# Transformer-style block: FFN, pooling and retention mixer, second FFN, final norm

A Trainium2 kernel in Tile, and a series of changes to it. Each change is traced through the code, then its result is given.

Every stage is a generator of (prep, body) steps, and `Flow.run` issues each prep four steps ahead of its body, with queued work popped in between. Products run on TensorE as three matmuls over high and low parts made by `split` or `split_scaled`; `strassen` groups form seven block products in three PSUM banks `a`, `b` and `c`, and `plain` steps accumulate over eight k tiles. ScalarE and VectorE evacuate the banks into SBUF tiles, and `load` moves tiles to and from DRAM spill tiles such as `ret`, `pooled` and `gates`. Each tag has a fixed number of slots (28 `mv`, 9 `t4`, 10 `c2`, 5 `wt`, 4 `raw`, 3 `tl`, 8 `ps`), handed out in the order the code first writes its tiles. Semaphores follow from the recorded accesses to each tile.

## The inputs

The reference program's inputs, by name, type and shape:

~~~text
x: float32 [1, 1024, 1024]
norm_ffn1: float32 [1, 1024]
ffn1_w_in: float32 [1, 1024, 5632]
ffn1_w_out: float32 [1, 2816, 1024]
norm_mix: float32 [1, 1024]
w_in: float32 [1, 1024, 7168]
gate_bias: float32 [1, 2, 1024]
pool_w: float32 [1, 4, 256, 256]
pool_scale: float32 [1, 1024]
w_ret_up: float32 [1, 1024, 1024]
w_pool_up: float32 [1, 1024, 1024]
w_out: float32 [1, 1024, 1024]
norm_ffn2: float32 [1, 1024]
ffn2_w_in: float32 [1, 1024, 5632]
ffn2_w_out: float32 [1, 2816, 1024]
norm_final: float32 [1024]
~~~

## The kernel

This version passes the check below.

~~~python
from collections import deque
from contextlib import ExitStack, contextmanager
from itertools import chain
import numpy as np
import concourse.bass as bass
from concourse import mybir
from concourse._compat import with_exitstack
F32 = mybir.dt.float32
F32R = mybir.dt.float32r
AF = mybir.ActivationFunctionType
ALU = mybir.AluOpType
ADD, SUB, MUL = ALU.add, ALU.subtract, ALU.mult
P = 128
S = 1024
D = 1024
KT = D // P
H = S // 2
DFF = 2816
FT = DFF // P
FH = FT // 2
NH = 4
HD = 256
CHUNK = 64
EPS = 1e-6
V_FFN1, V_MIX, V_FFN2, V_FINAL, V_SCALE, V_B0, V_B1 = (i * KT for i in range(7))
NV = 7 * KT
C_ID, C_ONE, C_CNT, C_KDEC, C_QDEC = 0, P, 2 * P, 2 * P + 64, 2 * P + 80
NC = 2 * P + 96
N_MV, N_T4, N_RAW, N_WT, N_TL, N_C2 = 28, 9, 4, 5, 3, 10
LOOK = 4
class Flow:
    def __init__(self):
        self.back, self.rate = deque(), 2
    def run(self, steps):
        ahead = deque()
        for step in chain(steps, [None] * LOOK):
            if step is not None:
                step[0]()
            ahead.append(step)
            if len(ahead) > LOOK:
                done = ahead.popleft()
                if done is not None:
                    done[1]()
                    self.some(self.rate)
    def some(self, n):
        while n and self.back:
            self.back.popleft()()
            n -= 1
    def until(self, ready):
        while not ready():
            self.back.popleft()()
    def add(self, *work):
        self.back.extend(work)
@with_exitstack
def block_kernel(ctx: ExitStack, tc, x, x_tok, vecs, f1_in, f1_out, w_in, pool_w, w_ret, w_pool, w_o,
                 f2_in, f2_out, rope, decay, consts, out):
    nc = tc.nc
    mm = nc.tensor.matmul
    tt = nc.vector.tensor_tensor
    stt = nc.vector.scalar_tensor_tensor
    act = nc.scalar.activation
    copy = nc.scalar.copy
    soon = tc.high_priority
    flow = Flow()
    cp = ctx.enter_context(tc.tile_pool(name="cp", bufs=1))
    sb = ctx.enter_context(tc.tile_pool(name="sb", bufs=1))
    ps = ctx.enter_context(tc.tile_pool(name="ps", bufs=8, space=bass.MemoryType.PSUM))
    dr = ctx.enter_context(tc.tile_pool(name="dr", bufs=1, space=bass.MemoryType.DRAM))
    def mv(name):
        return sb.tile([P, 2, H], F32R, tag="mv", bufs=N_MV, name=name)
    def wt(name):
        return sb.tile([P, 2, 4, P], F32R, tag="wt", bufs=N_WT, name=name)
    def raw(name):
        return sb.tile([P, S], F32, tag="raw", bufs=N_RAW, name=name)
    def tl(name):
        return sb.tile([P, S], F32, tag="tl", bufs=N_TL, name=name)
    def t4(name):
        return sb.tile([P, S], F32, tag="t4", bufs=N_T4, name=name)
    def c2(name):
        return sb.tile([P, H], F32, tag="c2", bufs=N_C2, name=name)
    def bank(name):
        return ps.tile([P, H], F32, tag="ps", name=name)
    def load(dst, src):
        nc.sync.dma_start(dst, src)
    def spill(name, n, width=S):
        return [dr.tile([P, width], F32, tag=f"{name}{i}", name=f"{name}{i}") for i in range(n)]
    def half(t, j):
        return t[:, j * H : (j + 1) * H]
    def flat(w, j, n=4):
        return w[:, j, :n].rearrange("p a b -> p (a b)")
    def split(hi, lo, src):
        copy(hi, src)
        tt(lo, src, hi.bitcast(F32), SUB)
    def split_scaled(hi, lo, src, by):
        act(hi, src, AF.Copy, scale=by)
        stt(lo, src, by, hi.bitcast(F32), MUL, SUB)
    def operand(src, name):
        m = mv(name)
        split(m[:, 0], m[:, 1], src)
        return m
    def weights(src, name):
        w = wt(name)
        n = src.shape[-1] // P
        split(flat(w, 0, n), flat(w, 1, n), src)
        return w
    def mm3(dst, w, m, start, stop):
        mm(dst, w[0], m[0], start=start, stop=False, skip_group_check=True)
        mm(dst, w[0], m[1], start=False, stop=False, skip_group_check=True)
        mm(dst, w[1], m[0], start=False, stop=stop, skip_group_check=True)
    def parts(m, at=slice(None)):
        return m[:, 0, at], m[:, 1, at]
    vec = cp.tile([P, NV], F32, name="vec")
    neg = cp.tile([P, NV], F32, name="neg")
    cst = cp.tile([P, NC], F32, name="cst")
    load(vec, vecs)
    warm = cp.tile([P, 1], F32, name="warm")
    nc.vector.memset(warm, 1.0)
    act(warm, warm, AF.Square)
    nc.vector.tensor_scalar(neg, vec, -1.0, None, MUL)
    ident, ones = cst[:, C_ID : C_ID + P], cst[:, C_ONE : C_ONE + P]
    def inverse_root(sums, n, name):
        m = sums.shape[-1]
        def st(k):
            return sb.tile([P, 8], F32, tag="st", bufs=10, name=f"{name}{k}")[:, :m]
        v, r0, r1, t = st("v"), st("r0"), st("r1"), st("t")
        nc.vector.tensor_scalar(v, sums, 1.0 / n, EPS, MUL, ADD)
        act(r0, v, AF.Sqrt)
        nc.vector.reciprocal(r1, r0)
        tt(t, r1, r1, MUL)
        tt(t, t, v, MUL)
        nc.vector.tensor_scalar(t, t, -0.5, 1.5, MUL, ADD)
        r = sb.tile([P, 8], F32, tag="rt", bufs=3, name=f"{name}r")[:, :m]
        tt(r, r1, t, MUL)
        return r
    def token_sums(ssq, tiles, name):
        sums = bank(f"{name}sum")
        for k, j in enumerate(tiles):
            mm(sums[:, k : k + 1], ssq[:, j * P : (j + 1) * P], ones[:, :1], start=k == 0, stop=True,
               skip_group_check=True)
        return sums[:, : len(tiles)]
    def spread(r, name):
        n = r.shape[-1]
        b = bank(f"{name}b")[:, : n * P]
        dg = c2(f"{name}dg")[:, : n * P]
        for j in range(n):
            nc.vector.tensor_scalar(dg[:, j * P : (j + 1) * P], ident, r[:, j : j + 1], None, MUL)
        mm(b, ones, dg, start=True, stop=True)
        return b
    class Norm:
        def __init__(self, name):
            self.name, self.ssq, self.seen = name, None, set()
        def square(self, mt, tokens, src):
            if self.ssq is None:
                self.ssq = t4(f"{self.name}ssq")
            dst = self.ssq[:, tokens]
            if tokens.start not in self.seen:
                act(dst, src, AF.Square)
                self.seen.update(range(tokens.start, tokens.stop, HD))
            else:
                q = c2(f"{self.name}q{mt}_{tokens.start}")[:, : tokens.stop - tokens.start]
                act(q, src, AF.Square)
                tt(dst, dst, q, ADD)
    class Next(Norm):
        def __init__(self, name, gain, keep=None):
            super().__init__(name)
            self.gain, self.keep = gain, keep
            self.M, self.tiles, self.t1s, self.rb = {}, {}, {}, None
        def quarter(self, mt, tokens, tile):
            src = tile[:, tokens]
            self.tiles[mt, tokens.start // H] = src
            if self.keep is not None:
                load(self.keep[mt][:, tokens], src)
            self.square(mt, tokens, src)
        def put(self, n, i, src, by=None):
            m = mv(f"{self.name}{n}{i}")
            if by is None:
                split(m[:, 0], m[:, 1], src)
            else:
                split_scaled(m[:, 0], m[:, 1], src, by)
            self.M[n, i] = m
        def g(self, mt, v=None):
            v = vec if v is None else v
            return v[:, self.gain + mt : self.gain + mt + 1]
        def r11(self, i):
            self.put("R11", i, self.tiles[i, 0], self.g(i))
        def r12(self, i):
            self.put("R12", i, self.tiles[i, 1], self.g(i))
        def r22(self, i):
            R22 = self.tiles[i + 4, 1]
            act(R22, R22, AF.Copy, scale=self.g(i + 4))
        def t2(self, i):
            R11, R12, R22 = self.tiles[i, 0], self.tiles[i, 1], self.tiles[i + 4, 1]
            t1 = self.t1s[i] = c2(f"{self.name}t1{i}")
            tt(t1, R12, R11, SUB)
            stt(R11, t1, self.g(i, neg), R22, MUL, ADD)
            self.put("T2", i, R11)
        def t1(self, i):
            self.put("T1", i, self.t1s.pop(i), self.g(i))
        def t3(self, i):
            R12, R22 = self.tiles[i, 1], self.tiles[i + 4, 1]
            stt(R12, R12, self.g(i, neg), R22, MUL, ADD)
            self.put("T3", i, R12)
        def r21(self, i):
            self.put("R21", i, self.tiles[i + 4, 0], self.g(i + 4))
        def p22(self, i):
            self.put("R22", i, self.tiles[i + 4, 1])
        def t4_(self, i):
            R21, T2 = self.tiles[i + 4, 0], self.tiles[i, 0]
            stt(R21, R21, self.g(i + 4), T2, MUL, SUB)
            self.put("T4", i, R21)
        def work(self, *steps):
            for f in steps:
                for i in range(4):
                    flow.add(lambda f=f, i=i: f(i))
        def stats(self, sums=None):
            def go():
                r = inverse_root(sums if sums is not None else token_sums(self.ssq, range(8), self.name), D, self.name)
                self.r_tok = r
                rb = t4(f"{self.name}rb")
                for q in range(2):
                    copy(half(rb, q), spread(r[:, 4 * q : 4 * q + 4], f"{self.name}{q}"))
                self.rb = rb
            flow.add(go)
        def operand(self, n, i):
            flow.until(lambda: (n, i) in self.M)
            return self.M[n, i]
        def rms(self):
            flow.until(lambda: self.rb is not None)
            return self.rb
    def strassen(nx, wa, wb, name, evac, end):
        t = {}
        def blocks():
            ra, rb = raw(f"{name}ra"), raw(f"{name}rb")
            load(ra, wa)
            load(rb, wb)
            t.update(L11=half(ra, 0), L12=half(ra, 1), L21=half(rb, 0), L22=half(rb, 1))
        def combine(n, a, b, op):
            t[n] = c2(f"{name}{n}")
            tt(t[n], t[a], t[b], op)
        def prep_w(n):
            def go():
                if n == "L11":
                    blocks()
                elif n == "S2":
                    combine("S1", "L21", "L22", ADD)
                    combine("S2", "S1", "L11", SUB)
                elif n == "S3":
                    combine("S3", "L11", "L21", SUB)
                elif n == "S4":
                    combine("S4", "L12", "S2", SUB)
                t["w", n] = weights(t[n], f"{name}w{n}")
            return go
        def prod(dst, w, m, start, stop):
            for i in range(4):
                mm3(t[dst], parts(t["w", w], i), parts(nx.operand(m, i)), start and i == 0, stop and i == 3)
        def u(n):
            t[n] = c2(f"{name}{n}")
            return t[n]
        def b1():
            t["a"] = bank(f"{name}a")
            prod("a", "L11", "R11", True, False)
            with soon():
                copy(u("p1"), t["a"])
        def b6():
            t["b"] = bank(f"{name}b")
            prod("b", "S2", "T2", True, False)
            with soon():
                tt(u("u2"), t["b"], t["p1"], ADD)
        def b5():
            t["c"] = bank(f"{name}c")
            prod("c", "S1", "T1", True, False)
        def b7():
            prod("b", "S3", "T3", False, False)
            with soon():
                tt(u("u3"), t["b"], t["p1"], ADD)
                evac((1, 1), t["c"], t["u3"])
        def b2():
            prod("a", "L12", "R21", False, True)
            with soon():
                evac((0, 0), t["a"], None)
        def b3():
            prod("c", "S4", "R22", False, True)
            with soon():
                evac((0, 1), t["c"], t["u2"])
        def b4():
            prod("b", "L22", "T4", False, True)
            with soon():
                evac((1, 0), t["b"], t["p1"])
            end()
        return [(prep_w("L11"), b1), (prep_w("S2"), b6), (prep_w("S1"), b5), (prep_w("S3"), b7),
                (prep_w("L12"), b2), (prep_w("S4"), b3), (prep_w("L22"), b4)]
    def in_turn(groups, order=range(7), first=2):
        groups = list(groups)
        steps = [g() for g in groups[:first]]
        for n in order:
            for g in steps:
                yield g[n]
        for g in groups[first:]:
            yield from g()
    def plain(M, nk, src, name, evac):
        t = {}
        for q in range(0, nk, 4):
            def prep(q=q):
                if q == 0:
                    t["raw"] = raw(f"{name}raw")
                    load(t["raw"][:, : nk * P], src)
                t[q] = weights(t["raw"][:, q * P : (q + 4) * P], f"{name}w{q}")
            def body(q=q):
                if q == 0:
                    t["dst"] = [bank(f"{name}d{j}") for j in range(2)]
                for i in range(4):
                    w = parts(t[q], i)
                    m = [parts(M(q + i)[j]) for j in range(2)]
                    first, final = q + i == 0, q + i == nk - 1
                    for j in range(2):
                        mm(t["dst"][j], w[0], m[j][0], start=first, stop=False)
                        mm(t["dst"][j], w[0], m[j][1], start=False, stop=False)
                    for j in range(2):
                        mm(t["dst"][j], w[1], m[j][0], start=False, stop=final)
                if q + 4 == nk:
                    evac(t["dst"])
            yield prep, body
    def ffn_in(nx, w, ops, name, start=None):
        R, T, B, T4 = ops
        hid = {}
        def group(g):
            gate_up = []
            def evac(which, in0, in1):
                if not gate_up:
                    new = tl if start and g == 0 else t4
                    gate_up.extend((new(f"{name}g{g}"), new(f"{name}u{g}")))
                tile, j = which
                dst = half(gate_up[tile], j)
                if in1 is not None:
                    tt(dst, in0, in1, ADD)
                elif nx.rb is not None:
                    tt(dst, in0, half(nx.rb, j), MUL)
                    return
                else:
                    copy(dst, in0)
                flow.add(lambda: tt(dst, dst, half(nx.rms(), j), MUL))
            def end():
                gate, up = gate_up
                def swish():
                    act(gate, gate, AF.Silu)
                def times(j):
                    tt(half(up, j), half(gate, j), half(up, j), MUL)
                flow.add(swish, lambda: times(0), lambda: times(1))
                hid[g] = up
                k = g % FH
                if g < FH:
                    return
                lo, hi, e = hid.pop(k), up, {}
                R11, R12, R21, R22 = half(lo, 0), half(lo, 1), half(hi, 0), half(hi, 1)
                def w1():
                    e["n"], e["m"] = t4(f"{name}n{k}"), c2(f"{name}m{k}")
                    tt(half(e["n"], 0), R12, R11, SUB)
                    tt(half(e["n"], 1), R22, R12, SUB)
                    load(B[k], e["n"])
                def w2():
                    tt(R12, R22, half(e["n"], 0), SUB)
                    load(R[k], lo)
                    load(T[k], hi)
                def w3():
                    tt(e["m"], R21, R12, SUB)
                    load(T4[k], e["m"])
                    done.add(k)
                flow.add(w1, w2, w3)
            if start and g == 0:
                return plain_group(nx, start, f"{name}{g}_", evac, end)
            return lambda: strassen(nx, w[g, 0], w[g, 1], f"{name}{g}_", evac, end)
        done = ops_done[name] = set()
        order = [g for k in range(FH) for g in (k, k + FH)]
        if start:
            return chain(group(0), in_turn((group(g) for g in order[1:]), (0, 4, 1, 2, 3, 5, 6)))
        return in_turn(group(g) for g in order)
    def plain_group(nx, blocks, name, evac, end):
        t, w = {}, {}
        def step(o, i, j):
            def prep():
                if j == 0:
                    w[o, i] = weights(blocks[2 * o + i], f"{name}w{o}{i}")
            def body():
                if i == 0:
                    t[o] = bank(f"{name}{o}{j}")
                for k in range(4):
                    mm3(t[o], parts(w[o, i], k), parts(nx.operand(("R11", "R12", "R21", "R22")[2 * i + j], k)),
                        i == 0 and k == 0, i == 1 and k == 3)
                if i == 1:
                    evac((o, j), t[o], None)
                    if (o, j) == (1, 1):
                        end()
            return prep, body
        return [step(o, i, j) for j in range(2) for i in range(2) for o in range(2)]
    ops_done = {}
    def ffn_out(ops, ready, w, res, name, sink, end, final=False):
        R, T, B, T4 = ops
        t, acc = {}, {}
        S1, S2, S3 = {}, {}, {}
        def kept(store, n, k):
            if k % 2 == 0:
                store[k // 2] = sb.tile([P, S], F32, tag="mv", bufs=N_MV, name=f"{name}{n}{k}")
            return half(store[k // 2], k % 2)
        def both(key, k, src):
            if k % 2 == 0:
                t[key] = (tl if key[0] != "L" else raw)(f"{name}{key}{k}")
                n = min(2, FH - k)
                for z in range(n):
                    load(half(t[key], z), src(k + z))
            return half(t[key], k % 2)
        def p1(k):
            flow.until(lambda: k in ready)
            r = tl(f"{name}r{k}")
            load(r, R[k])
            ra = raw(f"{name}ra{k}")
            load(ra, w[k, :, :S])
            if k == 6:
                for mt in range(KT):
                    acc[mt] = t4(f"{name}acc{mt}")
                    load(acc[mt], res[mt])
            t["x"] = half(ra, 0), half(ra, 1), both("L22a", k, lambda z: w[z, :, 2 * H : 3 * H])
            t["r"] = r
            return half(ra, 0), half(r, 0)
        def p6(k):
            L11, L21, L22 = t["x"]
            s1, s2, s3 = kept(S1, "s1", k), kept(S2, "s2", k), kept(S3, "s3", k)
            tt(s1, L21, L22, ADD)
            tt(s2, s1, L11, SUB)
            tt(s3, L11, L21, SUB)
            return s2, half(t["r"], 1)
        def p2(k):
            r = tl(f"{name}q{k}")
            load(half(r, 0), T[k][:, :H])
            load(half(r, 1), B[k][:, H:])
            t["r"] = r
            L12, s2 = both("L12", k, lambda z: w[z, :, 3 * H :]), half(S2[k // 2], k % 2)
            tt(s2, L12, s2, SUB)
            return L12, half(r, 0)
        def p7(k):
            return half(S3[k // 2], k % 2), half(t["r"], 1)
        def p5(k):
            return half(S1[k // 2], k % 2), both("T1", k, lambda z: B[z][:, :H])
        def p3(k):
            return half(S2[k // 2], k % 2), both("R22", k, lambda z: T[z][:, H:])
        def p4(k):
            return both("L22", k, lambda z: w[z, :, 2 * H : 3 * H]), both("T4", k, lambda z: T4[z])
        bk = {}
        def step(n, f, k, where, start, after):
            o = {}
            def prep():
                L, X = f(k)
                o["w"] = weights(L, f"{name}{n}w{k}")
                o["m"] = operand(X, f"{name}{n}m{k}")
            def body():
                if start and k == 0:
                    for i in range(4):
                        bk[where, i] = bank(f"{name}{n}{where}{i}")
                for i in range(4):
                    mm3(bk[where, i], parts(o["w"], i), parts(o["m"]), start and k == 0, k == FH - 1)
                    if k == FH - 1:
                        after(i)
            return prep, body
        def quarter(mt, j):
            return half(acc[mt], j)
        def onto(mt, j, where, i, last=True):
            q = quarter(mt, j)
            with soon():
                stt(q, bk[where, i], 0.5, q, MUL, ADD)
            if last:
                flow.add(lambda: sink(mt, slice(j * H, (j + 1) * H), acc[mt]))
        def after1(i):
            h = c2(f"{name}p1{i}")
            with soon():
                act(h, bk["a", i], AF.Copy, scale=0.5)
                tt(quarter(i, 1), quarter(i, 1), h, ADD)
            def rest():
                for j in (1, 0):
                    tt(quarter(i + 4, j), quarter(i + 4, j), h, ADD)
            flow.add(rest)
        def after6(i):
            onto(i, 1, "b", i, False)
        def after2(i):
            onto(i, 0, "a", i)
        def after7(i):
            onto(i + 4, 1, "b", i, False)
        def after5(i):
            onto(i + 4, 1, "a", i)
        def after3(i):
            onto(i, 1, "a", i)
            if i == 3:
                end(0)
        def after4(i):
            onto(i + 4, 0, "b", i)
            if i == 3:
                end(1)
        for k in range(FH):
            yield step("p1", p1, k, "a", True, after1)
            yield step("p6", p6, k, "b", True, after6)
        for k in range(FH):
            yield step("p2", p2, k, "a", False, after2)
            yield step("p7", p7, k, "b", False, after7)
        for k in range(FH):
            yield step("p5", p5, k, "a", True, after5)
        for k in range(FH):
            yield step("p3", p3, k, "a", False, after3)
        if not final:
            for k in range(FH):
                yield step("p4", p4, k, "b", False, after4)
            return
        L, X = {}, {}
        def part(i, z):
            tokens = slice(z * HD, (z + 1) * HD)
            q = acc[i + 4][:, tokens]
            with soon():
                stt(q, bk["b", i][:, tokens], 0.5, q, MUL, ADD)
            flow.add(lambda: sink(i + 4, tokens, acc[i + 4]))
            if i == 3:
                end(1 + z)
        def near(k):
            def prep():
                l, r = p4(k)
                L[k], X[k] = (operand(v, f"{name}p4{n}{k}") for v, n in ((l, "w"), (r, "m")))
            def body():
                flow.rate = 1
                for i in range(4):
                    mm3(bk["b", i][:, :HD], parts(L[k], slice(i * P, (i + 1) * P)), parts(X[k], slice(0, HD)), False,
                        k == FH - 1)
                    if k == FH - 1:
                        part(i, 0)
            return prep, body
        def far(i):
            def body():
                flow.rate = 6
                for k in range(FH):
                    mm3(bk["b", i][:, HD:], parts(L[k], slice(i * P, (i + 1) * P)), parts(X[k], slice(HD, H)), False,
                        k == FH - 1)
                part(i, 1)
            return (lambda: None), body
        for k in range(FH):
            yield near(k)
        for i in range(4):
            yield far(i)
    first = Next("n1", V_FFN1)
    xt = {mt: t4(f"x{mt}") for mt in range(KT)}
    ra, rb = raw("ra"), raw("rb")
    lead = half(ra, 0), half(ra, 1), half(rb, 0), half(rb, 1)
    def quarters(j, mts):
        for mt in mts:
            first.tiles[mt, j] = half(xt[mt], j)
            load(first.tiles[mt, j], x[mt, :, j * H : (j + 1) * H])
    load(lead[0], f1_in[0, 0, :, :H])
    quarters(0, range(4))
    load(lead[2], f1_in[0, 1, :, :H])
    load(lead[1], f1_in[0, 0, :, H:])
    quarters(0, range(4, 8))
    load(lead[3], f1_in[0, 1, :, H:])
    quarters(1, range(4))
    quarters(1, range(4, 8))
    load(cst, consts)
    first.work(first.r11, first.r21, first.r12, first.r22, first.p22, first.t2, first.t1, first.t3, first.t4_)
    x_sums = sb.tile([P, 8], F32, tag="ss", bufs=2, name="x_sums")
    def x_square(t):
        r = tl(f"xs{t}")
        load(r, x_tok[t])
        act(r, r, AF.Square, accum_out=x_sums[:, t : t + 1])
    for t in range(8):
        flow.add(lambda t=t: x_square(t))
    first.stats(x_sums)
    ops1 = spill("r", FH), spill("t", FH), spill("b", FH), spill("m", FH, H)
    h1, h2 = spill("h1", KT), spill("h2", KT)
    qs, ks, vs, gs, pooled = (spill(n, KT) for n in ("q", "k", "v", "g", "p"))
    gates = spill("gt", 2 * KT)
    pm, ret = spill("pm", KT), spill("ret", KT)
    def ffn1():
        yield from ffn_in(first, f1_in, ops1, "a", lead)
        yield from ffn_out(ops1, ops_done["a"], f1_out, x, "b", mix.quarter, end1)
    mix = Next("n2", V_MIX, h1)
    def end_of(nx):
        def end(part):
            if part == 0:
                nx.work(nx.r11, nx.r22, nx.t2, nx.t1, nx.t3, nx.p22)
            else:
                nx.work(nx.r21, nx.t4_)
                nx.stats()
        return end
    end1 = end_of(mix)
    tab, stored = {}, set()
    def await_stored(*names):
        flow.until(lambda: stored.issuperset(names))
    def rotary_tables():
        for n, z in (("cos", 0), ("sin", 1)):
            raw_t = tl(f"{n}raw")
            load(raw_t, rope[z])
            tab[n] = t4(n)
            tt(tab[n], raw_t, mix.rms(), MUL)
    def project(kind, n):
        at = {"q": 0, "k": KT, "v": 2 * KT, "g": 3 * KT, "p": 4 * KT, "t": 5 * KT}[kind] + 2 * n
        name = f"{kind}{n}"
        pair = []
        scaled = kind in "gpt"
        def evac(which, in0, in1):
            if not pair:
                pair.extend((t4(f"{name}A"), t4(f"{name}B")))
            tile, j = which
            dst = half(pair[tile], j)
            if in1 is None:
                if scaled:
                    tt(dst, in0, half(mix.rms(), j), MUL)
                else:
                    copy(dst, in0)
                return
            tt(dst, in0, in1, ADD)
            if scaled:
                tt(dst, dst, half(mix.rms(), j), MUL)
        def rotate(j):
            t = {}
            def a():
                if not tab:
                    rotary_tables()
                t["b"], t["c"] = c2(f"{name}b{j}"), c2(f"{name}c{j}")
                t["A"], t["B"] = (half(z, j) for z in pair)
                t["cos"], t["sin"] = half(tab["cos"], j), half(tab["sin"], j)
                tt(t["b"], t["B"], t["sin"], MUL)
                tt(t["c"], t["A"], t["sin"], MUL)
            def b():
                tt(t["A"], t["A"], t["cos"], MUL)
                tt(t["A"], t["A"], t["b"], SUB)
            def c():
                tt(t["B"], t["B"], t["cos"], MUL)
                tt(t["B"], t["B"], t["c"], ADD)
            return a, b, c
        def keep(dst):
            for i, z in enumerate(pair):
                load(dst[2 * n + i], z)
            stored.add(name)
        def swish(i):
            act(pair[i], pair[i], AF.Silu)
            load(gs[2 * n + i], pair[i])
            if i:
                stored.add(name)
        def gate(i):
            z, mt = pair[i], 2 * n + i
            act(z, z, AF.Sigmoid, bias=vec[:, V_B0 + mt : V_B0 + mt + 1])
            load(gates[mt], z)
            if i:
                stored.add(name)
        def window(i):
            win = 2 << n
            t = {}
            def double(step):
                s = t.get("s", pair[i])
                o = t["s"] = t4(f"{name}s{i}_{step}")
                tt(o[:, step:], s[:, step:], s[:, : S - step], ADD)
                copy(o[:, :step], s[:, :step])
            def mean():
                z, s = pair[i], t["s"]
                edge = sb.tile([P, 16], F32, tag="edge", bufs=2, name=f"{name}e{i}")
                tt(edge, s[:, :16], cst[:, C_CNT + 16 * n : C_CNT + 16 * n + 16], MUL)
                tt(edge, edge, z[:, :16], SUB)
                stt(s, s, 1.0 / win, z, MUL, SUB)
                copy(s[:, :16], edge)
                load(pooled[2 * n + i], s)
                if i:
                    stored.add(name)
            return *(lambda b=b: double(1 << b) for b in range(n + 1)), mean
        def end():
            if kind in "qk":
                flow.add(*rotate(0), *rotate(1), lambda: keep(qs if kind == "q" else ks))
                if (kind, n) == heavy[-1]:
                    flow.add(units[0].loads)
            elif kind == "v":
                flow.add(lambda: keep(vs))
            elif kind == "p":
                flow.add(*window(0), *window(1))
            else:
                f = swish if kind == "g" else gate
                flow.add(lambda: f(0), lambda: f(1))
        return lambda: strassen(mix, w_in[at], w_in[at + 1], name, evac, end)
    heavy = [(kind, n) for n in range(4) for kind in "pqk"]
    light = [(kind, n) for kind, m in (("v", 2), ("t", 8), ("g", 4)) for n in range(m)] + [("v", 2), ("v", 3)]
    order = light[:2] + [o for two in zip(heavy, light[2:14]) for o in two] + light[14:]
    def projections():
        for n, step in enumerate(in_turn(project(*o) for o in order)):
            if n == 28:
                flow.rate = 1
            yield step
        flow.rate = 2
    M = {}
    def pool(n):
        Mg, w = {}, []
        def prep():
            await_stored(f"p{n}")
            for i in range(2):
                r = raw(f"pl{n}{i}")
                load(r, pooled[2 * n + i])
                Mg[i] = [operand(half(r, j), f"pl{n}{i}{j}") for j in range(2)]
            r = raw(f"pw{n}")
            load(half(r, 0), pool_w[n])
            w.append(weights(half(r, 0), f"pw{n}"))
        def body():
            for i in range(2):
                mt = 2 * n + i
                dst = [bank(f"px{mt}{j}") for j in range(2)]
                for kt in range(2):
                    for j in range(2):
                        mm3(dst[j], parts(w[0], 2 * kt + i), parts(Mg[kt][j]), kt == 0, kt == 1)
                M[mt] = []
                for j in range(2):
                    m = mv(f"po{mt}{j}")
                    split_scaled(m[:, 0], m[:, 1], dst[j], vec[:, V_SCALE + mt : V_SCALE + mt + 1])
                    M[mt].append(m)
        return prep, body
    def pool_up():
        for mt in range(KT):
            def evac(dst, mt=mt):
                gt = raw(f"pg{mt}")
                await_stored(f"t{(KT + mt) // 2}")
                load(gt, gates[KT + mt])
                for j in range(2):
                    tt(half(gt, j), dst[j], half(gt, j), MUL)
                load(pm[mt], gt)
            yield from plain(M.get, KT, w_pool[mt], f"pu{mt}", evac)
    def fillers():
        for n in range(4):
            yield pool(n)
        yield from pool_up()
    def by_token(get, scale, name):
        slots = []
        for jj in range(2):
            b = bank(f"{name}b{jj}")
            m = mv(f"{name}{jj}")
            for z in range(2):
                for i in range(2):
                    j = 2 * jj + z
                    nc.tensor.transpose(b[:, z * HD + i * P : z * HD + (i + 1) * P], get(i)[:, j * P : (j + 1) * P],
                                        ident)
            for z in range(2):
                sl = slice(z * HD, (z + 1) * HD)
                split_scaled(m[:, 0, sl], m[:, 1, sl], b[:, sl], scale(2 * jj + z))
            slots.append(m)
        return slots
    def col(t, n):
        return t[:, n : n + 1]
    class Unit:
        def __init__(self, h, nh):
            self.h, self.nh, self.name = h, nh, f"{h}{nh}"
        def loads(self):
            await_stored(*(f"{n}{self.h}" for n in "qkv"))
            at = slice(self.nh * H, (self.nh + 1) * H)
            self.src = {}
            for n, spilled in (("v", vs), ("q", qs), ("k", ks)):
                r = self.src[n] = tl(f"{n}{self.name}")
                for i in range(2):
                    load(half(r, i), spilled[2 * self.h + i][:, at])
            if self.nh == 0:
                self.dec = sb.tile([P, H], F32, tag="dec", bufs=1, name=f"dec{self.h}")
                load(self.dec, decay[self.h])
                self.ss = sb.tile([P, 8], F32, tag="ss", bufs=2, name=f"ss{self.h}")
                self.O = {}
        def follow(self, u):
            self.dec, self.ss, self.O, self.state = u.dec, u.ss, u.O, u.state
        def values(self):
            self.V = by_token(lambda i: half(self.src["v"], i), lambda j: col(mix.r_tok, 4 * self.nh + j),
                              f"v{self.name}")
        def keys(self):
            self.kd = by_token(lambda i: half(self.src["k"], i), lambda j: col(cst, C_KDEC + 4 * self.h + j),
                               f"kd{self.h}")
        def operands(self):
            self.Q = [operand(half(self.src["q"], i), f"q{self.name}{i}") for i in range(2)]
            self.K = [operand(half(self.src["k"], i), f"k{self.name}{i}") for i in range(2)]
        def scores(self):
            self.sm = []
            for j in range(4):
                wid = H - j * P
                b = bank(f"s{self.name}{j}")
                for i in range(2):
                    mm3(b[:, :wid], parts(self.K[i], slice(j * P, (j + 1) * P)), parts(self.Q[i], slice(j * P, H)),
                        i == 0, i == 1)
                c = c2(f"sc{self.name}{j}")
                tt(c[:, :wid], b[:, :wid], self.dec[:, :wid], MUL)
                m = sb.tile([P, 2, H], F32R, tag="t4", bufs=N_T4, name=f"sm{self.name}{j}")
                split(m[:, 0, :wid], m[:, 1, :wid], c[:, :wid])
                self.sm.append(m)
        def cell(self, banks, t):
            return banks[t // 2][:, (t % 2) * HD : (t % 2 + 1) * HD]
        def v(self, j, at=None):
            o = (j % 2) * HD
            return parts(self.V[j // 2], slice(o, o + HD))
        def inner(self):
            self.ob = [bank(f"ob{self.name}{z}") for z in range(2)]
            for j in range(4):
                for t in range(j, 4):
                    mm3(self.cell(self.ob, t), parts(self.sm[j], slice((t - j) * P, (t - j + 1) * P)), self.v(j),
                        j == 0 and t % 2 == 0, j == t)
        def across(self):
            if self.nh == 0:
                b = bank(f"st{self.h}")
                for i in range(2):
                    for j in range(4):
                        o = (j % 2) * HD + i * P
                        mm3(b[:, i * HD : (i + 1) * HD], parts(self.kd[j // 2], slice(o, o + P)), self.v(j),
                            i == 0 and j == 0, j == 3)
                self.state = sb.tile([P, 2, H], F32R, tag="t4", bufs=N_T4, name=f"state{self.h}")
                split(self.state[:, 0], self.state[:, 1], b)
            else:
                self.xb = [bank(f"xb{self.h}{z}") for z in range(2)]
                for t in range(4):
                    for i in range(2):
                        mm3(self.cell(self.xb, t), parts(self.Q[i], slice(t * P, (t + 1) * P)),
                            parts(self.state, slice(i * HD, (i + 1) * HD)), i == 0 and t % 2 == 0, i == 1)
        def outputs(self):
            o = self.O[self.nh] = t4(f"o{self.name}")
            tiles = [o[:, t * HD : (t + 1) * HD] for t in range(4)]
            if self.nh == 0:
                for z in range(2):
                    copy(half(o, z), self.ob[z])
            else:
                for t in range(4):
                    act(tiles[t], self.cell(self.xb, t), AF.Copy, scale=col(cst, C_QDEC + 4 * self.h + t))
                for z in range(2):
                    tt(half(o, z), self.ob[z], half(o, z), ADD)
            for t in range(4):
                junk = c2(f"junk{self.name}{t}")
                act(junk[:, :HD], tiles[t], AF.Square, accum_out=col(self.ss, 4 * self.nh + t))
        def normalise(self):
            r = inverse_root(self.ss, HD, f"ir{self.h}")
            for nh in range(2):
                for t in range(4):
                    sl = self.O[nh][:, t * HD : (t + 1) * HD]
                    nc.vector.tensor_scalar(sl, sl, col(r, 4 * nh + t), None, MUL)
        def finish(self):
            for i in range(2):
                await_stored(f"g{self.h}")
                g = tl(f"rg{self.h}{i}")
                load(g, gs[2 * self.h + i])
                for nh in range(2):
                    b = bank(f"ot{self.h}{nh}{i}")
                    for t in range(4):
                        o = t * HD + i * P
                        nc.tensor.transpose(b[:, t * P : (t + 1) * P], self.O[nh][:, o : o + P], ident)
                    tt(half(g, nh), b, half(g, nh), MUL)
                load(ret[2 * self.h + i], g)
    units = [Unit(h, nh) for h in range(NH) for nh in range(2)]
    RET = {}
    def none():
        pass
    def take(kts):
        for kt in kts:
            r = tl(f"ret{kt}")
            load(r, ret[kt])
            RET[kt] = [operand(half(r, j), f"ret{kt}{j}") for j in range(2)]
    def retention():
        filler = fillers()
        def fill(n=1):
            for _ in range(n):
                f = next(filler, None)
                if f is not None:
                    yield f
        yield units[0].operands, units[0].values
        for n, u in enumerate(units):
            after = units[n + 1] if n + 1 < len(units) else None
            def scores(u=u, n=n):
                if u.nh == 1:
                    u.follow(units[n - 1])
                u.scores()
            def rest(u=u, after=after):
                u.inner()
                u.across()
                if after:
                    after.operands()
                u.outputs()
                if u.nh == 1:
                    u.normalise()
            yield none, scores
            if u.nh == 0:
                yield none, u.keys
                if n:
                    yield none, units[n - 1].finish
            yield from fill()
            if after:
                yield after.loads, after.values
            yield none, rest
            yield from fill()
        yield none, lambda: take(range(6))
        yield from fill(2)
        yield none, units[-1].finish
        yield from fill(2)
        yield none, lambda: take((6, 7))
    MG = {}
    def merge():
        for mt in range(KT):
            def evac(dst, mt=mt):
                gt, o = tl(f"rgt{mt}"), tl(f"rpm{mt}")
                load(gt, gates[mt])
                load(o, pm[mt])
                MG[mt] = []
                for j in range(2):
                    tt(half(gt, j), dst[j], half(gt, j), MUL)
                    tt(half(gt, j), half(gt, j), half(o, j), ADD)
                    MG[mt].append(operand(half(gt, j), f"mg{mt}{j}"))
            yield from plain(RET.get, KT, w_ret[mt], f"ru{mt}", evac)
        for mt in (0, 4, 1, 5, 2, 6, 3, 7):
            def evac(dst, mt=mt):
                base, h = tl(f"h1_{mt}"), t4(f"h2_{mt}")
                load(base, h1[mt])
                for j in range(2):
                    tt(half(h, j), dst[j], half(base, j), ADD)
                for j in range(2):
                    flow.add(lambda j=j: ffn2.quarter(mt, slice(j * H, (j + 1) * H), h))
                i = mt - 4
                if i >= 0:
                    flow.add(lambda: ffn2.r11(i), lambda: ffn2.r22(i), lambda: ffn2.t2(i),
                             lambda: ffn2.t1(i))
                if mt == 7:
                    ffn2.work(ffn2.t3)
                    ffn2.stats()
                    ffn2.work(ffn2.r21, ffn2.p22, ffn2.t4_)
            yield from plain(MG.get, KT, w_o[mt], f"wo{mt}", evac)
    ffn2 = Next("n3", V_FFN2, h2)
    ops2 = spill("r2", FH), spill("t2", FH), spill("b2", FH), spill("m2", FH, H)
    class Last(Norm):
        tiles = {}
        def quarter(self, mt, tokens, tile):
            self.tiles[mt] = tile
            self.square(mt, tokens, tile[:, tokens])
        def end(self, part):
            tokens = (slice(H, S), slice(0, HD), slice(HD, H))[part]
            at = {}
            def stats():
                r = inverse_root(token_sums(self.ssq, range(tokens.start // P, tokens.stop // P), f"fin{part}"), D,
                                 f"fin{part}")
                at["b"] = spread(r, f"fin{part}")
            def scale(mt):
                t = self.tiles[mt][:, tokens]
                stt(t, t, vec[:, V_FINAL + mt : V_FINAL + mt + 1], at["b"], MUL, MUL)
                load(out[mt, :, tokens], t)
            flow.add(stats, *(lambda mt=mt: scale(mt) for mt in range(KT)))
    fin = Last("n4")
    flow.run(chain(ffn1(), projections(), retention(), merge(), ffn_in(ffn2, f2_in, ops2, "c"),
                   ffn_out(ops2, ops_done["c"], f2_out, h2, "d", fin.quarter, fin.end, True)))
    flow.some(-1)
def tables():
    f = np.float32
    n = HD // 2
    inv = (f(10000.0) ** (-np.arange(n, dtype=f) / f(n))).astype(f)
    ang = (np.arange(S, dtype=f)[None, :] * inv[:, None]).astype(f)
    rope = np.stack([np.cos(ang), np.sin(ang)]).astype(f)
    m = np.arange(P)[:, None]
    c = np.arange(H)[None, :]
    seen = c // CHUNK >= m // CHUNK
    lg = np.log(1.0 - 2.0 ** (-5.0 - np.arange(NH, dtype=np.float64)))
    decay = np.stack([np.where(seen, np.exp(g * np.abs(c - m)), 0.0) * HD**-0.5 for g in lg]).astype(f)
    consts = np.zeros((P, NC), f)
    consts[:, C_ID : C_ID + P] = np.eye(P)
    consts[:, C_ONE : C_ONE + P] = 1.0
    for w in range(4):
        at = C_CNT + 16 * w
        consts[:, at : at + 16] = 1.0 / np.minimum(np.arange(16) + 1.0, 2.0 * 2**w)
    n = np.arange(P)[:, None] + P * np.arange(4)[None, :]
    for h, g in enumerate(lg):
        consts[:, C_KDEC + 4 * h : C_KDEC + 4 * h + 4] = np.exp(g * (H - 1 - n)) * HD**-0.5
        consts[:, C_QDEC + 4 * h : C_QDEC + 4 * h + 4] = np.exp(g * (n + 1))
    return rope, decay, consts
def lay_out(i):
    def tiles(w):
        k, n = w.shape
        return w.reshape(k // P, P, n // P, P).transpose(2, 1, 0, 3).reshape(n // P, P, k)
    def pairs(w):
        t = tiles(w)
        return np.stack([t[:FT], t[FT:]], axis=1)
    def halves(w):
        t = w.reshape(2, FH, P, 2, H)
        return np.stack([t[0, :, :, 0], t[0, :, :, 1], t[1, :, :, 1], t[1, :, :, 0]], axis=2).reshape(FH, P, 4 * H)
    rope, decay, consts = tables()
    cols = [i["norm_ffn1"], i["norm_mix"], i["norm_ffn2"], i["norm_final"], i["pool_scale"], i["gate_bias"]]
    vecs = np.concatenate([np.asarray(v).reshape(-1, P) for v in cols]).T
    return {
        "x": np.asarray(i["x"]).reshape(S, D).T.reshape(KT, P, S),
        "x_tok": np.asarray(i["x"]).reshape(8, P, D),
        "vecs": vecs,
        "f1_in": pairs(i["ffn1_w_in"][0]),
        "f1_out": halves(i["ffn1_w_out"][0]),
        "w_in": tiles(i["w_in"][0]),
        "pool_w": i["pool_w"][0].reshape(4, 2, P, 2 * P).transpose(0, 2, 1, 3).reshape(4, P, 4 * P),
        "w_ret": tiles(i["w_ret_up"][0]),
        "w_pool": tiles(i["w_pool_up"][0]),
        "w_o": tiles(i["w_out"][0]),
        "f2_in": pairs(i["ffn2_w_in"][0]),
        "f2_out": halves(i["ffn2_w_out"][0]),
        "rope": rope,
        "decay": decay,
        "consts": consts,
    }
def kernel(**inputs):
    import concourse.bacc as bacc
    import concourse.tile as tile
    from concourse.bass_utils import run_bass_kernel_spmd as run
    arrays = {n: np.ascontiguousarray(a) for n, a in lay_out({k: np.asarray(v) for k, v in inputs.items()}).items()}
    nc = bacc.Bacc("TRN2", target_bir_lowering=False, num_devices=1, dynamic_dma_scratch_size=1024)
    args = [nc.dram_tensor(f"in_{n}", a.shape, F32, kind="ExternalInput").ap() for n, a in arrays.items()]
    args.append(nc.dram_tensor("out_0", (KT, P, S), F32, kind="ExternalOutput").ap())
    with tile.TileContext(nc) as tc:
        block_kernel(tc, *args)
    r = run(nc, [{f"in_{n}": a for n, a in arrays.items()}], core_ids=[0])
    return np.ascontiguousarray(r.results[0]["out_0"].reshape(D, S).T).reshape(1, S, D)
~~~

## The check

Each version is built for the chip and then run in the instruction-level simulator with its race detector on. The run must end, and the outputs must be finite and agree with the reference within bounds. A version can fail by a data race (a PSUM bank conflict among them), a semaphore race, a deadlock, NaN or inf, wrong values, a read of memory that it has not written, or a refusal by the build. The simulator fills memory that was never written with NaN and refuses most reads of bytes that still belong to an earlier tile. Tile gives a tile its slot at its first write; tiles of one tag take their slots in the order in which the code first writes them, while other ready work may be reordered; a deadlock over slots is found when the kernel is built.

## Change 1, to the kernel above

~~~diff
--- before.py
+++ after.py
@@ -22,8 +22,8 @@
 HD = 256
 CHUNK = 64
 EPS = 1e-6
-V_FFN1, V_MIX, V_FFN2, V_FINAL, V_SCALE, V_B0, V_B1 = (i * KT for i in range(7))
-NV = 7 * KT
+V_FFN1, V_MIX, V_FFN2, V_FINAL, V_SCALE, V_B0, V_B1, V_ONE = (i * KT for i in range(8))
+NV = 8 * KT
 C_ID, C_ONE, C_CNT, C_KDEC, C_QDEC = 0, P, 2 * P, 2 * P + 64, 2 * P + 80
 NC = 2 * P + 96
 N_MV, N_T4, N_RAW, N_WT, N_TL, N_C2 = 28, 9, 4, 5, 3, 10
@@ -841,14 +841,18 @@
                     tt(half(g, nh), b, half(g, nh), MUL)
                 load(ret[2 * self.h + i], g)
     units = [Unit(h, nh) for h in range(NH) for nh in range(2)]
-    RET = {}
+    up = Next("ru", V_ONE)
     def none():
         pass
     def take(kts):
         for kt in kts:
-            r = tl(f"ret{kt}")
+            r = t4(f"ret{kt}")
             load(r, ret[kt])
-            RET[kt] = [operand(half(r, j), f"ret{kt}{j}") for j in range(2)]
+            up.tiles.update({(kt, j): half(r, j) for j in range(2)})
+        if 7 in kts:
+            up.work(up.r22, up.t2, up.t1, up.t3, up.r21, up.p22, up.t4_)
+        else:
+            up.work(up.r11)
     def retention():
         filler = fillers()
         def fill(n=1):
@@ -874,8 +878,6 @@
             yield none, scores
             if u.nh == 0:
                 yield none, u.keys
-                if n:
-                    yield none, units[n - 1].finish
             yield from fill()
             if after:
                 yield after.loads, after.values
@@ -884,22 +886,44 @@
         yield none, lambda: take(range(6))
         yield from fill(2)
         yield none, units[-1].finish
-        yield from fill(2)
         yield none, lambda: take((6, 7))
+        yield from fill(2 * KT)
     MG = {}
+    def group(i):
+        pair = []
+        name = f"ru{i}"
+        def evac(which, in0, in1):
+            if not pair:
+                pair.extend((t4(f"{name}A"), t4(f"{name}B")))
+            tile, j = which
+            dst = half(pair[tile], j)
+            if in1 is None:
+                copy(dst, in0)
+            else:
+                tt(dst, in0, in1, ADD)
+        def gate(z):
+            mt, t = i + 4 * z, pair[z]
+            g, o = tl(f"rgt{mt}"), tl(f"rpm{mt}")
+            load(g, gates[mt])
+            load(o, pm[mt])
+            for j in range(2):
+                flow.add(lambda j=j: tt(half(t, j), half(t, j), half(g, j), MUL),
+                         lambda j=j: tt(half(t, j), half(t, j), half(o, j), ADD))
+            def put():
+                MG[mt] = [operand(half(t, j), f"mg{mt}{j}") for j in range(2)]
+            flow.add(put)
+        def end():
+            for z in range(2):
+                gate(z)
+        return lambda: strassen(up, w_ret[i], w_ret[i + 4], name, evac, end)
+    PAIRED = (0, 4, 1, 5, 2, 6, 3, 7)
+    def merged(n):
+        mt = PAIRED[n]
+        flow.until(lambda: mt in MG)
+        return MG[mt]
     def merge():
-        for mt in range(KT):
-            def evac(dst, mt=mt):
-                gt, o = tl(f"rgt{mt}"), tl(f"rpm{mt}")
-                load(gt, gates[mt])
-                load(o, pm[mt])
-                MG[mt] = []
-                for j in range(2):
-                    tt(half(gt, j), dst[j], half(gt, j), MUL)
-                    tt(half(gt, j), half(gt, j), half(o, j), ADD)
-                    MG[mt].append(operand(half(gt, j), f"mg{mt}{j}"))
-            yield from plain(RET.get, KT, w_ret[mt], f"ru{mt}", evac)
-        for mt in (0, 4, 1, 5, 2, 6, 3, 7):
+        yield from in_turn(group(i) for i in range(4))
+        for mt in PAIRED:
             def evac(dst, mt=mt):
                 base, h = tl(f"h1_{mt}"), t4(f"h2_{mt}")
                 load(base, h1[mt])
@@ -915,7 +939,7 @@
                     ffn2.work(ffn2.t3)
                     ffn2.stats()
                     ffn2.work(ffn2.r21, ffn2.p22, ffn2.t4_)
-            yield from plain(MG.get, KT, w_o[mt], f"wo{mt}", evac)
+            yield from plain(merged, KT, w_o[mt], f"wo{mt}", evac)
     ffn2 = Next("n3", V_FFN2, h2)
     ops2 = spill("r2", FH), spill("t2", FH), spill("b2", FH), spill("m2", FH, H)
     class Last(Norm):
@@ -972,7 +996,8 @@
         t = w.reshape(2, FH, P, 2, H)
         return np.stack([t[0, :, :, 0], t[0, :, :, 1], t[1, :, :, 1], t[1, :, :, 0]], axis=2).reshape(FH, P, 4 * H)
     rope, decay, consts = tables()
-    cols = [i["norm_ffn1"], i["norm_mix"], i["norm_ffn2"], i["norm_final"], i["pool_scale"], i["gate_bias"]]
+    cols = [i["norm_ffn1"], i["norm_mix"], i["norm_ffn2"], i["norm_final"], i["pool_scale"], i["gate_bias"],
+            np.ones(D, np.float32)]
     vecs = np.concatenate([np.asarray(v).reshape(-1, P) for v in cols]).T
     return {
         "x": np.asarray(i["x"]).reshape(S, D).T.reshape(KT, P, S),
@@ -984,7 +1009,7 @@
         "pool_w": i["pool_w"][0].reshape(4, 2, P, 2 * P).transpose(0, 2, 1, 3).reshape(4, P, 4 * P),
         "w_ret": tiles(i["w_ret_up"][0]),
         "w_pool": tiles(i["w_pool_up"][0]),
-        "w_o": tiles(i["w_out"][0]),
+        "w_o": tiles(i["w_out"][0]).reshape(KT, P, 2, 4, P).transpose(0, 1, 3, 2, 4).reshape(KT, P, D),
         "f2_in": pairs(i["ffn2_w_in"][0]),
         "f2_out": halves(i["ffn2_w_out"][0]),
         "rope": rope,
~~~

The change computes the `w_ret` product with `strassen` groups over a `Next` named `up`, reorders `w_o` to match `PAIRED`, and drops the `units[n - 1].finish` step from the loop in `retention`. Two things are to be checked: whether every `ret` tile that `take` loads has been written by a `finish`, and whether the block order of `w_o` matches the order in which `merged` returns operands.

`finish` stores the mixer result through `load(ret[2 * self.h + i], g)` for `i` in 0 and 1, so one call fills the two tiles of one head. `retention` now calls it in a single place, `yield none, units[-1].finish`. `units` has eight entries and the last has `h` 3, so that call fills `ret[6]` and `ret[7]`. The deleted step served `n` = 2, 4 and 6, which were heads 0, 1 and 2 and therefore `ret[0]` to `ret[5]`.

`take(range(6))` then runs `load(r, ret[kt])` for `kt` 0 to 5. Six of the eight tiles are read with no store in front of them, and `ret[0]` is the first.

The new `w_o` layout puts k tile `i + 4z` at block `2i + z`, giving 0, 4, 1, 5, 2, 6, 3, 7. `merged(n)` returns `MG[PAIRED[n]]` in that same sequence, so this place holds.

The DMA from `ret[0]` copies memory that was never written. On a chip those bytes would be arbitrary as well, and heads 0 to 2 would be missing from the output.

Verdict: it produces NaN or inf.

Result: the version produced NaN or inf.

~~~text
NonfiniteError: ret0_230 has 131072 nan elements, 100%
~~~

## Change 2, to the kernel above

~~~diff
--- before.py
+++ after.py
@@ -372,7 +372,7 @@
         done = ops_done[name] = set()
         order = [g for k in range(FH) for g in (k, k + FH)]
         if start:
-            return chain(group(0), in_turn((group(g) for g in order[1:]), (0, 4, 1, 2, 3, 5, 6)))
+            return chain(group(0), in_turn((group(g) for g in order[1:]), (0, 1, 2, 3, 4, 5, 6)))
         return in_turn(group(g) for g in order)
     def plain_group(nx, blocks, name, evac, end):
         t, w = {}, {}
~~~

The change makes the interleaved `strassen` groups of the first `ffn_in` run their steps in natural order, so `b2` follows `b7` instead of `b1`. Two things are to be checked: whether the ten `c2` slots hold the sums, `p1`, `u2` and `t1` tiles that are live together, and whether banks `a`, `b` and `c` hold the right partial sum at each evacuation.

Ahead of the first `b1`, each of the two groups writes `S1` and `S2`, and `first.t2` writes four `t1` tiles, which is eight `c2` tiles. `weights` on each `S1` and the four `first.t1` calls, two after each `b1`, release six of them while the two `p1` tiles arrive. From there the lasting tiles are `S2`, `p1` and `u2` of both groups, six in all. `S3`, `S4` and `u3` pass through one at a time, and preparing `S4` also ends `S2`. The live count in code order peaks at eight, within ten.

Bank `a` is started by `b1` and copied to `p1`. `b6`, `b5` and `b7` write only `b` and `c`, so `b2` still adds L12·R21 onto the first product before `evac((0, 0)`. `b` is read after `b6`, `b7` and `b4`, and `c` after `b7` and then `b3`, in that sequence.

The Trainium skill's PSUM page says a starting matmul clears written-bits over its own bank. Two groups use six separate banks of eight, so neither group clears another sum.

Verdict: it passes the check.

Result: the version passed the check.

## Change 3, to the kernel above

~~~diff
--- before.py
+++ after.py
@@ -22,8 +22,8 @@
 HD = 256
 CHUNK = 64
 EPS = 1e-6
-V_FFN1, V_MIX, V_FFN2, V_FINAL, V_SCALE, V_B0, V_B1 = (i * KT for i in range(7))
-NV = 7 * KT
+V_FFN1, V_MIX, V_FFN2, V_FINAL, V_SCALE, V_B0, V_B1, V_ONE = (i * KT for i in range(8))
+NV = 8 * KT
 C_ID, C_ONE, C_CNT, C_KDEC, C_QDEC = 0, P, 2 * P, 2 * P + 64, 2 * P + 80
 NC = 2 * P + 96
 N_MV, N_T4, N_RAW, N_WT, N_TL, N_C2 = 28, 9, 4, 5, 3, 10
@@ -841,14 +841,18 @@
                     tt(half(g, nh), b, half(g, nh), MUL)
                 load(ret[2 * self.h + i], g)
     units = [Unit(h, nh) for h in range(NH) for nh in range(2)]
-    RET = {}
+    up = Next("ru", V_ONE)
     def none():
         pass
     def take(kts):
         for kt in kts:
-            r = tl(f"ret{kt}")
+            r = t4(f"ret{kt}")
             load(r, ret[kt])
-            RET[kt] = [operand(half(r, j), f"ret{kt}{j}") for j in range(2)]
+            up.tiles.update({(kt, j): half(r, j) for j in range(2)})
+        if 7 in kts:
+            up.work(up.r22, up.t2, up.t1, up.t3, up.r21, up.p22, up.t4_)
+        else:
+            up.work(up.r11)
     def retention():
         filler = fillers()
         def fill(n=1):
@@ -874,32 +878,55 @@
             yield none, scores
             if u.nh == 0:
                 yield none, u.keys
-                if n:
-                    yield none, units[n - 1].finish
             yield from fill()
             if after:
                 yield after.loads, after.values
             yield none, rest
-            yield from fill()
+            if u.nh == 0 and n:
+                yield none, units[n - 1].finish
+            if n < 3:
+                yield from fill()
         yield none, lambda: take(range(6))
         yield from fill(2)
         yield none, units[-1].finish
-        yield from fill(2)
         yield none, lambda: take((6, 7))
+        yield from fill(2 * KT)
     MG = {}
+    def group(i):
+        pair = []
+        name = f"ru{i}"
+        def evac(which, in0, in1):
+            if not pair:
+                pair.extend((t4(f"{name}A"), t4(f"{name}B")))
+            tile, j = which
+            dst = half(pair[tile], j)
+            if in1 is None:
+                copy(dst, in0)
+            else:
+                tt(dst, in0, in1, ADD)
+        def gate(z):
+            mt, t = i + 4 * z, pair[z]
+            g, o = tl(f"rgt{mt}"), tl(f"rpm{mt}")
+            load(g, gates[mt])
+            load(o, pm[mt])
+            for j in range(2):
+                flow.add(lambda j=j: tt(half(t, j), half(t, j), half(g, j), MUL),
+                         lambda j=j: tt(half(t, j), half(t, j), half(o, j), ADD))
+            def put():
+                MG[mt] = [operand(half(t, j), f"mg{mt}{j}") for j in range(2)]
+            flow.add(put)
+        def end():
+            for z in range(2):
+                gate(z)
+        return lambda: strassen(up, w_ret[i], w_ret[i + 4], name, evac, end)
+    PAIRED = (0, 4, 1, 5, 2, 6, 3, 7)
+    def merged(n):
+        mt = PAIRED[n]
+        flow.until(lambda: mt in MG)
+        return MG[mt]
     def merge():
-        for mt in range(KT):
-            def evac(dst, mt=mt):
-                gt, o = tl(f"rgt{mt}"), tl(f"rpm{mt}")
-                load(gt, gates[mt])
-                load(o, pm[mt])
-                MG[mt] = []
-                for j in range(2):
-                    tt(half(gt, j), dst[j], half(gt, j), MUL)
-                    tt(half(gt, j), half(gt, j), half(o, j), ADD)
-                    MG[mt].append(operand(half(gt, j), f"mg{mt}{j}"))
-            yield from plain(RET.get, KT, w_ret[mt], f"ru{mt}", evac)
-        for mt in (0, 4, 1, 5, 2, 6, 3, 7):
+        yield from in_turn(group(i) for i in range(4))
+        for mt in PAIRED:
             def evac(dst, mt=mt):
                 base, h = tl(f"h1_{mt}"), t4(f"h2_{mt}")
                 load(base, h1[mt])
@@ -915,7 +942,7 @@
                     ffn2.work(ffn2.t3)
                     ffn2.stats()
                     ffn2.work(ffn2.r21, ffn2.p22, ffn2.t4_)
-            yield from plain(MG.get, KT, w_o[mt], f"wo{mt}", evac)
+            yield from plain(merged, KT, w_o[mt], f"wo{mt}", evac)
     ffn2 = Next("n3", V_FFN2, h2)
     ops2 = spill("r2", FH), spill("t2", FH), spill("b2", FH), spill("m2", FH, H)
     class Last(Norm):
@@ -972,7 +999,8 @@
         t = w.reshape(2, FH, P, 2, H)
         return np.stack([t[0, :, :, 0], t[0, :, :, 1], t[1, :, :, 1], t[1, :, :, 0]], axis=2).reshape(FH, P, 4 * H)
     rope, decay, consts = tables()
-    cols = [i["norm_ffn1"], i["norm_mix"], i["norm_ffn2"], i["norm_final"], i["pool_scale"], i["gate_bias"]]
+    cols = [i["norm_ffn1"], i["norm_mix"], i["norm_ffn2"], i["norm_final"], i["pool_scale"], i["gate_bias"],
+            np.ones(D, np.float32)]
     vecs = np.concatenate([np.asarray(v).reshape(-1, P) for v in cols]).T
     return {
         "x": np.asarray(i["x"]).reshape(S, D).T.reshape(KT, P, S),
@@ -984,7 +1012,7 @@
         "pool_w": i["pool_w"][0].reshape(4, 2, P, 2 * P).transpose(0, 2, 1, 3).reshape(4, P, 4 * P),
         "w_ret": tiles(i["w_ret_up"][0]),
         "w_pool": tiles(i["w_pool_up"][0]),
-        "w_o": tiles(i["w_out"][0]),
+        "w_o": tiles(i["w_out"][0]).reshape(KT, P, 2, 4, P).transpose(0, 1, 3, 2, 4).reshape(KT, P, D),
         "f2_in": pairs(i["ffn2_w_in"][0]),
         "f2_out": halves(i["ffn2_w_out"][0]),
         "rope": rope,
~~~

The change computes the `w_ret` product with `strassen` groups over a `Next` named `up`, reorders `w_o` for `PAIRED`, and moves each earlier head's `finish` behind the next `rest`. Two things are to be checked: whether every `ret` tile is written by a `finish` before `take` loads it, and whether the `t4` and `mv` slots can be released in the order the new first writes need.

`finish` fills `ret[2h]` and `ret[2h + 1]`. The step `if u.nh == 0 and n:` fires at `n` = 2, 4 and 6 and calls it for heads 0, 1 and 2, whose `normalise` ran in the preceding unit's `rest`. `take(range(6))` follows the loop, and `units[-1].finish` stands before `take((6, 7))`. Every `ret` load has its store ahead of it.

In code order ahead of a delayed `finish`, `t4` holds at most two old `O` tiles, four `sm`, one state and one new `O`: eight of nine. The two `rg` tiles of `finish` take `tl` slots that `values` and `operands` free without it. `take` then holds six `ret` tiles beside head 3's two `O`; `finish` frees those two before the last two `ret` tiles. The closing reads of `ret` tiles, in `up.work`, write no new `t4` tile.

In `mv`, sixteen `po` tiles plus `R11`, `T2` and `T1` make 28. `T3` and later puts wait for `pool_up`, whose steps write no `mv` tile. The sixteen `MG` operands wait for group 3's matmuls; until then the eight pair tiles of four groups fit nine `t4` slots, so no group waits on `MG`.

Verdict: it passes the check.

Result: the version passed the check.

## Change 4, on top of change 2

~~~diff
--- before.py
+++ after.py
@@ -372,7 +372,7 @@
         done = ops_done[name] = set()
         order = [g for k in range(FH) for g in (k, k + FH)]
         if start:
-            return chain(group(0), in_turn((group(g) for g in order[1:]), (0, 1, 2, 3, 4, 5, 6)))
+            return chain(group(0), in_turn((group(g) for g in order[1:]), (0, 4, 1, 2, 3, 5, 6), 3))
         return in_turn(group(g) for g in order)
     def plain_group(nx, blocks, name, evac, end):
         t, w = {}, {}
~~~

The change restores the step order that runs `b2` straight after `b1` and passes 3 as `first`, so `in_turn` interleaves three `strassen` groups in the first `ffn_in`. Two things are to be checked: whether the eight `ps` banks cover the accumulators that three groups hold open, and whether the four `raw` slots can serve the `ra` and `rb` tiles of three groups at once.

With step 4 second, each of the three groups runs `b2` directly after the round of `b1`, and `evac((0, 0)` empties `a` before any `b6` opens `b`. Three groups therefore hold three `a` banks, then three `b` and three `c`: six of eight. The banks suffice.

`order[1:]` begins 11, 1, 12, and `blocks` takes two `raw` tiles per group. The preps of group 0 finish with the lead pair, so groups 11 and 1 fill all four slots. Group 12's `load(ra, wa)` comes next and needs one of them.

Each held `ra` still has to be read by `weights` for `L12`, and each held `rb` by `weights` for `L22`. Those reads write `wt` tiles, and the code order of `wt` is `L11` of 11, 1, 12, then `L12` of 11, 1, 12, with `L22` last. Group 12's `L11` operand must be written first, and it reads `half(ra, 0)` of group 12. That `ra` waits for a `raw` slot, all four slots wait for later `wt` writes, and those writes wait for that `ra`. The circle is closed.

Verdict: it deadlocks.

Result: the version deadlocked.

~~~text
DeadlockException: Deadlock detected!
Tile a12_ra_428 (needed by I-430, InstDMACopy from kernel.py::84) is waiting for a slot of tag 'raw' of pool 'sb' (bufs=4); all of that tag's slots are held by a11_ra_384, a11_rb_385, a1_ra_406, a1_rb_407.
Tile dec1_9810 (needed by I-9811, InstDMACopy from kernel.py::84) is waiting for a slot of tag 'dec' of pool 'sb' (bufs=1); all of that tag's slots are held by dec0_9316.
If the tiles on a line above must be live at the same time, raise bufs= for their tag or give some of them another tag.
  line 1002, in kernel: with tile.TileContext(nc) as tc:
~~~
